# A change to a kernel

A Trainium2 kernel in raw Bass. Each change is traced through the code before it is run; then its result is given, and at the end why.

## The inputs

From the reference program:

~~~python
D_MODEL = 1024
BATCH = 1
SEQ = 512
DEPTH = 2
GRID_W = 64
CTX_LEN = 256
HEAD_DIM = 64
MIX_WIDTH = D_MODEL
ATT_WIDTH = MIX_WIDTH // 2
RET_WIDTH = MIX_WIDTH // 4
FOURIER_WIDTH = MIX_WIDTH - ATT_WIDTH - RET_WIDTH
ATT_Q_HEADS = ATT_WIDTH // HEAD_DIM
ATT_KV_HEADS = ATT_Q_HEADS // 4
ATT_GROUP = ATT_Q_HEADS // ATT_KV_HEADS
KV_WIDTH = ATT_KV_HEADS * HEAD_DIM
WINDOW = 128
BLOCK = 128
RET_HEADS = RET_WIDTH // HEAD_DIM
RET_CHUNK = 128
FOURIER_GROUPS = 4
FOURIER_DIM = FOURIER_WIDTH // FOURIER_GROUPS
PROJ_SIZES = (ATT_WIDTH, KV_WIDTH, KV_WIDTH, RET_WIDTH, RET_WIDTH, RET_WIDTH, RET_WIDTH, RET_WIDTH, FOURIER_WIDTH)
PROJ_WIDTH = ATT_WIDTH + 2 * KV_WIDTH + 5 * RET_WIDTH + FOURIER_WIDTH
D_FF = 4 * D_MODEL
N_MOD = 6
ROPE_BASE = 10000.0
EPS = 1e-6
NEG_INF = -1e30
kernel_name = 'hybrid_parallel_heads_dit_block'
_drawn_inputs = setup_inputs
def setup_inputs(seed: int = 0) -> dict:
    key = jax.random.key(seed)
    ks = jax.random.split(key, 20)
    f32 = jnp.float32
    def nrm(k, shape, scale):
        return jax.random.normal(k, shape, f32) * scale
    base_logit = jnp.asarray(np.log(2.0 ** (5 + np.arange(RET_HEADS)) - 1.0), f32)
    return {
        'x': nrm(ks[0], (BATCH, SEQ, D_MODEL), 1.0),
        'c': nrm(ks[1], (BATCH, D_MODEL), 1.0),
        'ctx': nrm(ks[2], (BATCH, CTX_LEN, D_MODEL), 1.0),
        'c_ctx': nrm(ks[3], (D_MODEL,), 1.0),
        'w_mod': nrm(ks[4], (DEPTH, D_MODEL, N_MOD * D_MODEL), 0.5 * D_MODEL ** -0.5),
        'b_mod': nrm(ks[5], (DEPTH, N_MOD * D_MODEL), 0.01),
        'norm1_g': 1.0 + nrm(ks[6], (DEPTH, D_MODEL), 0.01),
        'norm2_g': 1.0 + nrm(ks[7], (DEPTH, D_MODEL), 0.01),
        'w_in': nrm(ks[8], (DEPTH, D_MODEL, PROJ_WIDTH), D_MODEL ** -0.5),
        'w_out': nrm(ks[9], (DEPTH, MIX_WIDTH, D_MODEL), MIX_WIDTH ** -0.5),
        'q_norm_g': 1.0 + nrm(ks[10], (DEPTH, HEAD_DIM), 0.01),
        'k_norm_g': 1.0 + nrm(ks[11], (DEPTH, HEAD_DIM), 0.01),
        'attn_sink': nrm(ks[12], (DEPTH, ATT_Q_HEADS), 0.5),
        'ret_decay_logit': base_logit[None, None, :] + nrm(ks[13], (DEPTH, 2, RET_HEADS), 0.1),
        'ret_gn_g': 1.0 + nrm(ks[14], (DEPTH, RET_WIDTH), 0.01),
        'fourier_w': nrm(ks[15], (DEPTH, FOURIER_GROUPS, FOURIER_DIM, FOURIER_DIM), FOURIER_DIM ** -0.5),
        'w_ff1': nrm(ks[16], (DEPTH, D_MODEL, D_FF), D_MODEL ** -0.5),
        'w_ff2': nrm(ks[17], (DEPTH, D_FF, D_MODEL), D_FF ** -0.5),
    }
def setup_inputs(seed=0):
    import zlib
    import numpy as np
    out = dict(_drawn_inputs(seed))
    spreads = {}
    factors = {'norm1_g': 8.0,
     'norm2_g': 8.0,
     'q_norm_g': 8.0,
     'k_norm_g': 8.0,
     'attn_sink': 8.0,
     'ret_gn_g': 8.0}
    for name, (base, spread) in spreads.items():
        noise = np.random.default_rng([zlib.crc32(name.encode()), seed]).standard_normal(out[name].shape)
        drawn = base * np.exp(spread * noise) if base else spread * noise
        out[name] = jnp.asarray(drawn.astype(out[name].dtype))
    for name, factor in factors.items():
        out[name] = (out[name] * factor).astype(out[name].dtype)
    return out
~~~

## The kernel

This version passes the check below. Parts that the changes do not touch are left out, as marked.

~~~python
import concourse.bass as bass
from concourse import mybir
from contextlib import ExitStack
P = 128
D, DEPTH, LAT, CTX = 1024, 2, 512, 256
KT = D // P
NT, NL = (LAT + CTX) // P, LAT // P
COLS = LAT + CTX
HD = 64
FL, FC = LAT // 2 + 1, CTX // 2 + 1
GROUPS = [(0, 512), (512, 512), (1024, 512), (1536, 512), (2048, 256)]
DFF = 4096
# ... lines 13 to 19 left out
NMOD = 48
MCH = 512
NST = 5
# ... lines 23 to 39 left out
def build(nc, a):
# ... lines 41 to 57 left out
    (Xin, rows, maskf, modst), (Zs, Zc), (Pb, PTs, AO, klk, modat, matt, kh), (Hhi, Hlo, tmpt), (Shi, Slo), (Pq, Pk, Pr, Pg, Pu) = overlay(
        [("Xin", [P, NT, D], fp32), ("rows", [P, 2, P], fp32), ("maskf", [P, 2, P], fp32),
         ("modst", [P, NST, UE], fp32)],
        [("Zs", [P, 2, 2, LAT], fp32), ("Zc", [P, 2, 2, CTX], fp32)],
        [("Pb", [P, 2, 640], fp32), ("PTs", [P, 2, 640], fp32), ("AO", [P, 512], fp32), ("klk", [P, NT, 512], f32r),
         ("modat", [P, NSA, UE], fp32), ("matt", [P, 2, 2, MCH], fp32), ("kh", [P, 2, COLS], f32r)],
# ... lines 64 to 68 left out
    (Tb, Ab, sqb, _, macc), (outs,), (_, _, scr), (qT, kT, rqT, rkT) = overlay(
        [("Tb", [P, 2, COLS], fp32), ("Ab", [P, 2, COLS], fp32), ("sqb", [P, 2, COLS], fp32), ("skip_scr", [P, COLS], fp32),
         ("macc", [P, 2, 512], fp32)],
        [("outs", [P, NL, D], fp32)],
        [("skip_q", [P, 4, COLS], fp32), ("skip_k", [P, COLS], fp32), ("scr", [P, 3, 512], fp32)],
        [("qT", [P, 4, COLS], fp32), ("kT", [P, COLS], fp32), ("rqT", [P, 2, COLS], fp32), ("rkT", [P, 2, COLS], fp32)])
    raw = sb("raw", [P, 2, UE])
    (qs,), (W3,), (modraw,) = overlay([("qs", [P, 2, 2, 4, P], f32r)], [("W3", [P, 2, UE], f32r)], [("modraw", [P, 2, UE], fp32)])
# ... lines 77 to 94 left out
    csil = sb("csil", [P, KT, 2])
    modT = sb("modT", [P, DEPTH, NMOD, 2])
# ... lines 97 to 117 left out
    vm = sb("vm", [P, NT, 4])
    epst = sb("epst", [P, 1])
    def pb(name, n):
        return stack.enter_context(nc.psum_tensor(name, [P, n], fp32))
    psA, psB, psS = pb("psA", 1024), pb("psB", 1024), pb("psS", 1024)
# ... lines 123 to 129 stand in the diff
        kq_hi kl_ready kl_zero qb_hi qb_lo s_ready s_max s_exp pt_ready pt_evac pv_ready es_in es_out ao_ready aoT_ready aoT_hi aoT_lo
        lin_ready relu_done h_full h_hi h_lo resid_done prep_lg prep_e prep_act prep_w prep_wd prep_dm out_T out_a out_d
        act pool_init mask_ready""".split()
    S = {n: stack.enter_context(nc.semaphore(n)) for n in names}
    raw_in = [stack.enter_context(nc.semaphore(f"raw_in{i}")) for i in range(3)]
    mod_in = [stack.enter_context(nc.semaphore(f"mod_in{i}")) for i in range(2)]
    modat_in = [stack.enter_context(nc.semaphore(f"modat_in{i}")) for i in range(NSA)]
    modst_in = [stack.enter_context(nc.semaphore(f"modst_in{i}")) for i in range(NST)]
# ... lines 138 to 142 left out
    TT = [NT, NL]
    CW = [COLS, LAT]
    LATENT, CONTEXT, BOTH = (0, LAT), (LAT, COLS), (0, COLS)
    NORMS = [(0, 0, BOTH), (0, 1, LATENT), (0, 1, CONTEXT), (1, 0, LATENT), (1, 0, CONTEXT), (1, 1, LATENT)]
# ... lines 147 to 189 left out
    def kv_at(e):
        bank = (ps6[:, :], ps7[:, :], psS[:, 0:512], psS[:, 512:1024])[e // 2 % 4]
# ... lines 192 to 196 left out
    def kl_at(g):
        return klk[:, 3 * g:3 * g + 3, 256:512]
    NST_E = 2 * (NT - 1)
    Q_TR = [TR_FIRST[l] + TT[l] + 3 for l in range(DEPTH)]
    def norm_at(j):
        return (Tb, Ab)[j // 2 % 2][:, j % 2, :]
# ... lines 203 to 208 stand in the diff
        return S[a_lo_name(j)], 4 * n + j // 2 + 1
    TAIL0 = UP + UO + 63
    def in_tail(u):
        return TAIL0 <= u < BASE[1]
    def slot_of(u):
# ... lines 214 to 255 left out
    def _(sp):
        def w_load(u, slot, dst, src, first):
            if not first:
                sp.wait_ge(S["lo_done"], (slot_before(u) if isinstance(u, int) else u - 2) + 1)
            sp.dma_start(dst, src).then_inc(raw_in[slot], 16)
        def m_load(w, slot, dst, src):
            if not isinstance(w, int) or w > MOD0 + 1:
                sp.wait_ge(S["mod_used"], w - 1 - MOD0)
            sp.dma_start(dst, src).then_inc(mod_in[slot], 16)
        r8 = lambda slot: raw[:, slot, :].rearrange("p (k n) -> p k n", k=8)
        r2 = lambda slot: raw[:, slot, :].rearrange("p (k n) -> p k n", k=2)
# ... lines 267 to 270 left out
        def proj_src(l, u):
            g, part = u // 4, u % 4
            c0, n = GROUPS[g]
            k = 2 if n == 512 else 4
            v = a["w_in"][l].rearrange("(k p) n -> p k n", p=P)
            return v[:, part * k:(part + 1) * k, c0:c0 + n]
# ... lines 277 to 280 left out
        def tmp_load(l):
            for i, nme in enumerate(("q_norm_g", "k_norm_g")):
                sp.dma_start(qkg[:, i, :], a[nme][l].partition_broadcast(P)).then_inc(S["tmp_in"], 16)
            sp.dma_start(gng[:, :], a["ret_gn_g"][l].partition_broadcast(P)).then_inc(S["tmp_in"], 16)
            sp.dma_start(tmpt[:, 0:TMP_W], a["table"][:, T_TMP:TABLE]).then_inc(S["tmp_in"], 16)
            for pp in range(2):
                sp.dma_start(fw[:, pp, :], a["fourier_w"][l, 2 * pp:2 * pp + 2].rearrange("g c d -> (g c) d"))\
                    .then_inc(S["tmp_in"], 16)
        con = S["consts_in"]
# ... lines 290 to 295 left out
        def first_mod(i):
            if i >= NST:
                before = i - NST
                sp.wait_ge(S[("mod_first", "mod_pe")[before % 2]], before // 2 + 1)
            w = 8 * (1 - i % 2) + i // 2
            sp.dma_start(modst[:, i % NST, :].rearrange("p (k n) -> p k n", k=2), mod_src(0, w // 4, w % 4)).then_inc(modst_in[i % NST], 16)
        def x_load(half, sem):
            for t in range(NT):
                rows_ = a["x"][0, t * P:(t + 1) * P] if t < NL else a["ctx"][0, (t - NL) * P:(t - NL + 1) * P]
                sp.dma_start(Xin[:, t, half * 512:half * 512 + 512], rows_[:, half * 512:half * 512 + 512]).then_inc(S[sem], 16)
        for i in range(16):
            first_mod(i)
            if i == 2:
# ... lines 309 to 316 stand in the diff
        sp.dma_start(sinkb[:, :, :], a["attn_sink"].partition_broadcast(P)).then_inc(late_, 16)
        sp.dma_start(dlog[:, :, :], a["ret_decay_logit"].rearrange("l a h -> l (a h)").partition_broadcast(P)).then_inc(late_, 16)
        tmp_load(0)
        def beside(w):
            m_load(w, w % 2, m2(w % 2), mod_src(0, w // 4, w % 4))
        def amid(i):
            if i == 0:
                sp.wait_ge(S["g_cent"], NT)
            if i >= NSA:
                sp.wait_ge(S["mod_used"], MID + i - NSA + 1 - MOD0)
# ... lines 327 to 330 left out
        for l in range(DEPTH):
            u0 = BASE[l]
            for u in range(UP):
                dst = (r2 if u < 16 else r4)((u0 + u) % 2)
                if u0 + u >= 2:
                    w_load(u0 + u, (u0 + u) % 2, dst, proj_src(l, u), False)
# ... lines 337 to 359 left out
            def half(c, mod):
                for k in range(8):
                    u = uf + 4 + c * 8 + k
                    slot = (uf + k) % 2
# ... lines 364 to 367 left out
                    if mod:
                        slot = (MOD1 + k) % 2
# ... lines 370 to 388 left out
            for i, (w, c, k) in enumerate(last):
                u = uf + 60 + i
                x = raws[slot_of(u)]
                if u == TAIL0:
                    sp.wait_ge(S["mod_evac"], 24)
# ... lines 394 to 397 left out
        for t in range(NL):
            sp.wait_ge(S["out_a"] if t % 2 == 0 else S["out_d"], t // 2 + 1)
            sp.dma_start(a["out"][0, t * P:(t + 1) * P, :], outs[:, t, :]).then_inc(S["stored"], 16)
        sp.wait_ge(S["stored"], 16 * NL)
    @blk.gpsimd
    def _(pool):
# ... lines 404 to 416 left out
        def rotate(v, t, ready, out_sem):
# ... lines 418 to 422 left out
            nc.gpsimd.tensor_tensor(h4(tmp[:, 0:256]), h4(v), c.unsqueeze(1).to_broadcast([P, 4, HD]), ALU.mult).then_inc(S["rot_step"], 1)
            for f in range(2):
                nc.gpsimd.tensor_tensor(halves(tmp[:, 256:512])[:, :, f, :], halves(v)[:, :, 1 - f, :],
                                        sn[:, f, :].unsqueeze(1).to_broadcast([P, 4, HD // 2]), ALU.mult).then_inc(S["rot_step"], 1)
# ... lines 427 to 429 left out
        def norm(n):
            c0, c1 = NORMS[n][2]
            for j in range(1, KT, 2):
                pool.wait_ge(S["a_hi"], 8 * n + j + 1)
                nc.gpsimd.tensor_tensor(Alo[:, j, c0:c1], norm_at(j)[:, c0:c1], Ahi[:, j, c0:c1], ALU.subtract).then_inc(S["a_lo_odd"], 1)
        def low_stash(i):
            if i == 0:
                pool.wait_ge(S["mod_used"], MID + 8 - MOD0)
            if i == NSA:
                pool.wait_ge(S["modp_ready"], 7)
# ... lines 440 to 443 left out
        for l in range(DEPTH):
            if l == 0:
                norm(0)
                low_parts(2, 10)
                pool.wait_ge(S["late_in"], 64)
# ... lines 449 to 459 left out
            for j in range(NT - 1):
                for d in range(2):
                    t = WALK[d][j]
                    e = 2 * j + d
                    if t < NL:
                        pool.wait_ge(S["rk_ready"], l * NL + t + 1)
                    else:
                        pool.wait_ge(S["p_ready"], evac_index[l, 2, t])
                    nc.gpsimd.tensor_tensor(kz_at(e).rearrange("p (h d) -> p h d", h=4), Pr[:, t, 0:256].rearrange("p (h d) -> p h d", h=4),
                                            ZE[:, d, :].unsqueeze(2).to_broadcast([P, 4, HD]), ALU.mult).then_inc(S["kz_ready"], 1)
            def decayed_queries(t):
                if t >= 2:
                    pool.wait_ge(S["ret_ready"], l * NT + t - 1)
                for d in range(2):
                    nc.gpsimd.tensor_tensor(xq_at(t).rearrange("p (d q n) -> p d q n", d=2, q=2)[:, d], rqT[:, :, t * P:(t + 1) * P],
                                            XQ[:, d, :, :], ALU.mult).then_inc(S["xq_ready"], 1)
# ... lines 476 to 478 left out
            for t in range(TT[l]):
                pool.wait_ge(S["p_ready"], evac_index[l, 3, t])
                nc.gpsimd.tensor_tensor(Pg[:, t, :].rearrange("p (d n) -> p d n", d=2), Pg[:, t, :].rearrange("p (d n) -> p d n", d=2),
                                        gng[:, :].unsqueeze(1).to_broadcast([P, 2, 256]), ALU.mult).then_inc(S["gg_ready"], 1)
# ... lines 483 to 493 left out
            for t in range(TT[l]):
# ... lines 495 to 500 left out
                nc.gpsimd.tensor_tensor(c3, c3, gst[:, t % 3, 3, :].unsqueeze(2).to_broadcast([P, 8, HD]), ALU.mult).then_inc(S["g_gate"], 1)
# ... lines 502 to 524 left out
    def _(act):
        def hi(slot, round_, sem, value):
            act.wait_ge(raw_in[slot], round_ * 16 + 16)
            if sem is not None:
                act.wait_ge(S[sem], value)
            nc.scalar.activation(whis[slot], raws[slot], ACT.Copy).then_inc(S["hi_done"], 1)
        def hi_static(u):
            if u < UNITS:
                sem, value = unit_through(slot_before(u)) if u >= 2 else (None, 0)
                if u == TAIL0:
                    sem, value = "mod_used", MOD1 + 48 - MOD0
# ... lines 536 to 541 left out
        def hi_stash(i):
# ... lines 543 to 547 left out
            nc.scalar.activation(Shi[:, i, :], raw[:, u % 2, :], ACT.Copy).then_inc(S["hi_done"], 1)
        def stat_squares(n, m, ready, value):
            c0, c1 = NORMS[n][2]
# ... lines 551 to 555 left out
            nc.scalar.activation(sqb[:, m % 2, c0:c1], X[:, m, c0:c1], ACT.Square).then_inc(S["stat_sq"], 1)
        def norm_root(n):
            t0, t1 = NORMS[n][2][0] // P, NORMS[n][2][1] // P
            act.wait_ge(S["stat_done"], n + 1)
            sums = psS[:, t0:t1] if n else ssq[:, :, 0]
            nc.scalar.activation(rstd[:, 0, t0:t1], sums, ACT.Sqrt, scale=1.0 / D, bias=epst[:, 0:1]).then_inc(S["rt_sqrt"], 1)
        def norm_hi(n, k):
            l, g, span = NORMS[n]
            act.wait_ge(S["a_full"], 8 * n + k + 1)
            sh = modT[:, l, 24 * g + k, :]
            for dst in (Ahi[:, k, :], norm_at(k)) if k % 2 and n not in WIDE_LOW else (Ahi[:, k, :],):
                for c0, c1, s in columns_of(span):
                    last = nc.scalar.activation(dst[:, c0:c1], norm_at(k)[:, c0:c1], ACT.Identity, bias=sh[:, s:s + 1])
            last.then_inc(S["a_hi"], 1)
# ... lines 570 to 577 left out
        def prep_tables(l):
            act.wait_ge(S["prep_lg"], 4 * l + 4)
            act.wait_ge(S["tmp_in"], 96 * (l + 1))
# ... lines 581 to 591 left out
        act.wait_ge(S["par_ready"], 2)
        nc.scalar.activation(csil[:, :, :], parT[:, 32:48].rearrange("p (s k) -> p k s", s=2), ACT.Silu).then_inc(S["csil_ready"], 1)
        def x_copy(m):
            act.wait_ge(S["xT_ready"], m + 1)
            nc.scalar.activation(X[:, m, :], pair[m % 2][:, 0:COLS], ACT.Copy).then_inc(S["x_ready"], 1)
        def x_square(t):
            if t == 0:
                act.wait_ge(S["xa_in"], 16 * NT)
                act.wait_ge(S["xb_in"], 16 * NT)
            link(nc.scalar.activation(sq_junk, Xin[:, t, :], ACT.Square, accum_out=ssq[:, t, 0:1]))
        def row_copy(c):
# ... lines 603 to 630 stand in the diff
                if last_of_group:
                    g = u // 4
                    if g == 4:
                        act.wait_ge(S["prep_dm"], 2 * l + 2)
                    for j, (gg, t, w) in enumerate(tiles):
# ... lines 636 to 643 left out
                        if g == 2:
                            nc.scalar.activation(dst[:, 0:256], src[:, 0:256], ACT.Copy, scale=HD ** -0.5).then_inc(S["p_ready"], 1)
                            nc.scalar.activation(dst[:, 256:512], src[:, 256:512], ACT.Copy).then_inc(S["p_ready"], 1)
                        else:
                            nc.scalar.activation(dst, src, ACT.Silu if g == 3 else ACT.Copy).then_inc(S["p_ready"], 1)
# ... lines 649 to 654 stand in the diff
                if u == 1:
                    prep(l)
                if u == 2:
                    prep_tables(l)
                if u == 9:
                    act.wait_ge(S["qk_var"], l + 1)
                    nc.scalar.activation(srt[:, :, :], ssq[:, :, :], ACT.Sqrt).then_inc(S["qk_sqrt"], 1)
            if l == 0:
                act.wait_ge(S["rk_ready"], NL)
            for j, (kind, i) in enumerate(trs[l]):
# ... lines 665 to 668 left out
                elif kind == "k":
                    dst, src = kT[:, :], src[:, 0:COLS]
                else:
                    dst, src = (rqT if kind == "rq" else rkT)[:, i, 0:CW[l]], src[:, 0:CW[l]]
                nc.scalar.activation(dst, src, ACT.Copy).then_inc(S["tr_evac"], 1)
            act.wait_ge(S["mod_used"], DFT_FIRST[l] + NL - MOD0)
            za = psA[:, :].rearrange("p (a b) -> p a b", a=2)
            nc.scalar.activation(Zs[:, 0, :, 0:FL], za[:, :, 0:FL], ACT.Copy)
            nc.scalar.activation(Zs[:, 0, :, FL:LAT], za[:, :, LAT - FL:0:-1], ACT.Copy).then_inc(S["za_evac"], 1)
            if l == 0:
                act.wait_ge(S["mod_used"], DFT_FIRST[0] + NL + 1 - MOD0)
                for s in range(2):
                    zc = psS[:, s * 512:(s + 1) * 512].rearrange("p (a b) -> p a b", a=2)
                    nc.scalar.activation(Zc[:, s, :, 0:FC], zc[:, :, 0:FC], ACT.Copy)
                    nc.scalar.activation(Zc[:, s, :, FC:CTX], zc[:, :, CTX - FC:0:-1], ACT.Copy, scale=1.0 - 2 * s).then_inc(S["zc_evac"], 1)
            for g in range(2):
                for half_ in range(2):
                    nc.scalar.activation(kh[64 * half_:64 * half_ + 64, g, :], kT[64 * g:64 * g + 64, :], ACT.Copy).then_inc(S["kq_hi"], 1)
            def query_hi(b):
                if b >= 2:
                    act.wait_ge(S["s_ready"], ITEM_FIRST[l] + 8 * (b - 1))
                for g in range(2):
                    q = slice(64 * g, 64 * g + 64)
                    nc.scalar.activation(qs[q, b % 2, g, :, :], qT[q, :, b * P:(b + 1) * P], ACT.Copy).then_inc(S["qb_hi"], 1)
# ... lines 693 to 695 left out
            nc.scalar.activation(Ahi[:, 6:8, 0:LAT], psA[:, :].rearrange("p (a b) -> p a b", a=2), ACT.Copy).then_inc(S["y_hi"], 1)
            if l == 0:
                act.wait_ge(S["y_ready"], 2)
                nc.scalar.activation(Ahi[:, 6:8, LAT:COLS], psB[:, 0:512].rearrange("p (a b) -> p a b", a=2), ACT.Copy).then_inc(S["y_hi"], 1)
            def retention(s):
                if 1 <= s < TT[l] + 1:
# ... lines 702 to 705 left out
                    nc.scalar.activation(sq_at(t), psS[:, (t % 2) * 512:(t % 2) * 512 + 512], ACT.Square, scale=HD ** -0.5).then_inc(S["g_sq"], 1)
                    act.wait_ge(S["g_var"], r + 1)
                    nc.scalar.activation(gst[:, t % 3, 2, :], gst[:, t % 3, 1, :], ACT.Sqrt, bias=epst[:, 0:1]).then_inc(S["g_sqrt"], 1)
                if 3 <= s < TT[l] + 3:
                    t, r = s - 3, l * NT + s - 3
                    act.wait_ge(S["rT_ready"], r + 1)
                    nc.scalar.activation(Ahi[:, 4:6, t * P:(t + 1) * P], (ps6, ps7)[t % 2][:, 0:256].rearrange("p (a b) -> p a b", a=2), ACT.Copy).then_inc(S["rT_hi"], 1)
            def attention(s):
                if 2 <= s < n_items + 2:
# ... lines 715 to 719 left out
                    nc.scalar.activation(PTs[:, it % 2, 0:w], psS[:, 0:w], ACT.Copy).then_inc(S["pt_evac"], 1)
# ... lines 721 to 735 left out
                if s >= 12 and (s - 12) % 8 == 0 and (s - 12) // 8 < TT[l]:
                    b = (s - 12) // 8
                    act.wait_ge(S["aoT_ready"], l * NT + b + 1)
                    nc.scalar.activation(Ahi[:, 0:4, b * P:(b + 1) * P], (ps6, ps7)[b % 2][:, :].rearrange("p (a b) -> p a b", a=4), ACT.Copy).then_inc(S["aoT_hi"], 1)
# ... lines 740 to 747 left out
            def relu(f, hpar, p, k, value, span, at=0):
                c0, c1 = span
                act.wait_ge(S["lin_ready"], value)
                nc.scalar.activation(Tb[:, k % 2, c0:c1], pair[p][:, at + c0:at + c1], ACT.Relu).then_inc(S["relu_done"], 1)
                act.wait_ge(S["h_full"], f + 1)
                nc.scalar.activation(Hhi[:, hpar, k, c0:c1], Ab[:, k % 2, c0:c1], ACT.Copy).then_inc(S["h_hi"], 1)
# ... lines 754 to 821 left out
        for t in (0, 2):
            act.wait_ge(S["out_T"], t + 1)
            nc.scalar.activation(outs[:, t, :], pair[0][:, :], ACT.Copy).then_inc(S["out_a"], 1)
    @blk.vector
    def _(dve):
        V = nc.vector
# ... lines 828 to 834 left out
        def mod_op(used, w, wd, part, src, acc, kk, s):
            new = part == 0 and kk == 0
            if not new:
                if kk == 0 and s == 1:
                    if not isinstance(w, int) or w > 0:
                        dve.wait_ge(used, w)
                else:
                    dve.wait_ge(S["mod_step"], wd * 3 + (kk and s + 1))
            col = csil[:, 2 * part + kk, s:s + 1]
            if new:
                ins = V.tensor_scalar(acc[:, s, :], src[:, kk * MCH:(kk + 1) * MCH], col, None, ALU.mult)
            else:
                ins = V.scalar_tensor_tensor(out=acc[:, s, :], in0=src[:, kk * MCH:(kk + 1) * MCH], scalar=col,
                                             in1=acc[:, s, :], op0=ALU.mult, op1=ALU.add)
            ins.then_inc(used if kk and s else S["mod_step"], 1)
        def mod_unit(used, w, wd, part, src, acc):
            for kk in range(2):
                for s in range(2):
                    mod_op(used, w, wd, part, src, acc, kk, s)
        def mod_unit_lat(used, w, wd, part, src, acc):
            col = csil[:, 2 * part:2 * part + 2, 0:1]
            if part == 0:
                ins = V.tensor_scalar(acc[:, 0, :], src[:, 0:MCH], col[:, 0], None, ALU.mult)
            else:
                dve.wait_ge(used, w)
                ins = V.scalar_tensor_tensor(out=acc[:, 0, :], in0=src[:, 0:MCH], scalar=col[:, 0], in1=acc[:, 0, :], op0=ALU.mult, op1=ALU.add)
            ins.then_inc(S["mod_step"], 3)
# ... lines 862 to 871 stand in the diff
                            bc(bmodT[:, l, bass.ds(chunk * 4, 4)], 2, [P, 4, streams]), ALU.add).then_inc(S["mod_evac"], 1)
        def gain(l, k, t0=0, t1=KT):
            g, n = parT[:, 16 * k + 8 * l + t0:16 * k + 8 * l + t1], 1 if l == DEPTH - 1 and k else 2
            link(V.scalar_tensor_tensor(out=gs[:, l, k, t0:t1, 0:n], in0=modT[:, l, 24 * k + 8 + t0:24 * k + 8 + t1, 0:n], scalar=1.0,
                                        in1=bc(g, 2, [P, t1 - t0, n]), op0=ALU.add, op1=ALU.mult))
        def norm_root(n):
            t0, t1 = NORMS[n][2][0] // P, NORMS[n][2][1] // P
            dve.wait_ge(S["rt_sqrt"], n + 1)
            V.reciprocal(rstd[:, 1, t0:t1], rstd[:, 0, t0:t1]).then_inc(S["rstd_ready"], 1)
        def norm_low(n, j):
            l, k, span = NORMS[n]
            dve.wait_ge(S["a_hi"], 8 * n + j + 1)
            for c0, c1, s in columns_of(span):
                last = V.scalar_tensor_tensor(out=Alo[:, j, c0:c1], in0=norm_at(j)[:, c0:c1], scalar=modT[:, l, 24 * k + j, s:s + 1],
                                              in1=Ahi[:, j, c0:c1], op0=ALU.add, op1=ALU.subtract)
            last.then_inc(S[a_lo_name(j)], 1)
        def norm_full(n, j):
            l, k, span = NORMS[n]
            if j == 0:
                dve.wait_ge(S["rb_ready"], n + 1)
            if j >= 4 and j % 2:
# ... lines 893 to 899 stand in the diff
                    norm_low(n, j - 1)
                if j == KT - 1:
                    norm_low(n, j)
            elif j % 2:
                norm_low(n, j - 1)
        def norm(n):
            norm_root(n)
            for j in range(KT):
                norm_full(n, j)
        def sq_add(n, m):
            c0, c1 = NORMS[n][2]
# ... lines 911 to 913 left out
            V.tensor_tensor(sq_sums[:, c0:c1], sqb[:, 0, c0:c1] if m == 1 else sq_sums[:, c0:c1], sqb[:, m % 2, c0:c1], ALU.add).then_inc(S["sq_sum"], 1)
        def prep_logit(l):
            x = dlog[:, l, :]
            link(V.tensor_scalar(lgt[:, 0, 8:16], x, -1.0, None, ALU.mult))
            link(V.tensor_tensor(lgt[:, 0, 0:8], x, lgt[:, 0, 8:16], ALU.max), "prep_lg")
            link(V.tensor_scalar(lgt[:, 3, 8:16], x, 0.0, None, ALU.min))
        def prep_gains(l):
            dve.wait_ge(S["tmp_in"], 96 * (l + 1))
            for i in range(2):
                g = qkg[:, i, :]
                link(V.tensor_tensor(ropeg[:, :, 2 * i, :], rope[:, :, 0, :], bc(g, 1, [P, NL, HD]), ALU.mult))
                for f in range(2):
# ... lines 926 to 928 left out
                    for r in range(2):
                        link(V.tensor_tensor(o[:, :, r, f, :], s[:, :, r, f, :], bc(gsw[:, r, :], 1, [P, NL, 16]), ALU.mult))
# ... lines 931 to 935 left out
        def prep_masks(l):
            dve.wait_ge(S["prep_act"], 15 * (l + 1))
            for d in range(2):
                m = tmpt[:, (TMP_MPOS, TMP_MNEG)[d]:(TMP_MPOS, TMP_MNEG)[d] + P]
                link(V.tensor_tensor(decay[:, d, :, :], decay[:, d, :, :], bc(m, 1, [P, 4, P]), ALU.mult), "prep_dm")
        def fourier_copy(l):
            dve.wait_ge(S["prep_w"], l + 1)
            for s in range(2):
                q = slice(64 * s, 64 * s + 64)
                link(V.tensor_copy(WCS[q, :, :, 64 * s:64 * s + 64],
                                   ps7[q, 0:256].rearrange("p (a b c) -> p a b c", a=2, b=2)), "prep_wd")
        dve.wait_ge(S["pool_init"], 3)
        dve.wait_ge(S["rows_T"], 2)
        link(V.tensor_copy(bmodT[:, :, :].rearrange("p a b -> p (a b)"), ps7[:, 0:96]), "par_ready")
        link(V.tensor_copy(parT[:, :], ps7[:, 96:144]), "par_ready")
        dve.wait_ge(S["csil_ready"], 1)
# ... lines 952 to 979 stand in the diff
        link(V.tensor_copy(maskr[:, :, :], maskf[:, :, :]), "mask_ready")
        link(V.tensor_scalar(nsink[:, :, :], sinkb[:, :, :], -1.0, None, ALU.mult))
        def resid(l, chunk, m, p, value, span):
            dve.wait_ge(S["lin_ready"], value)
            for c0, c1, s in columns_of(span):
                last = V.scalar_tensor_tensor(out=X[:, m, c0:c1], in0=pair[p][:, c0:c1], scalar=modT[:, l, 8 * chunk + m, s:s + 1],
                                              in1=X[:, m, c0:c1], op0=ALU.mult, op1=ALU.add)
            last.then_inc(S["resid_done"], 1)
        def late(i, acc):
            w = LATE + i
            dve.wait_ge(mod_in[w % 2], 16 * mod_loads(w))
            mod_unit(S["mod_used"], w - MOD0, 28 + i, i % 4, modraw[:, w % 2, :], acc)
        for l in range(DEPTH):
# ... lines 993 to 995 left out
            def rotate(v, nh, C, Sn, r, out_sem):
                n, i = nh * HD, HD // (2 * r)
                v3 = v.rearrange("p (h d) -> p h d", h=nh)
                link(V.tensor_tensor(scr[:, 1, 0:n].rearrange("p (h d) -> p h d", h=nh), v3, bc(C, 1, [P, nh, HD]), ALU.mult))
# ... lines 1000 to 1005 left out
                link(V.tensor_tensor(v, scr[:, 1, 0:n], scr[:, 2, 0:n], ALU.add), out_sem)
# ... lines 1007 to 1022 left out
            def qk(t):
                for v, nh, c0, i, sem in ((Pq[:, t, :], 8, 0, 0, "q_ready"), (Pk[:, t, 0:P], 2, 8, 1, "k_ready")):
# ... lines 1025 to 1030 left out
                    else:
                        link(V.tensor_tensor(v3, v3, bc(qkg[:, i, :], 1, [P, nh, HD]), ALU.mult), sem)
# ... lines 1033 to 1042 left out
            for u in range(2, UP):
                if l == 0:
                    if u in (8, 12, 16):
                        mod_reduce(0, u // 4 + 2, u // 4)
                    if u == 4:
                        dve.wait_ge(*a_lo(0, KT - 1))
# ... lines 1049 to 1078 left out
            dve.wait_ge(S["mod_used"], DFT_FIRST[l] + NL - MOD0)
            zb = psB[:, :].rearrange("p (a b) -> p a b", a=2)
            V.tensor_copy(Zs[:, 1, :, 0:FL], zb[:, :, 0:FL])
            V.tensor_scalar(Zs[:, 1, :, FL:LAT], zb[:, :, LAT - FL:0:-1], -1.0, None, ALU.mult).then_inc(S["zb_evac"], 1)
            states(8, NST_E)
            dve.wait_ge(S["y_hi"], 2 * l + 1)
            V.tensor_tensor(Alo[:, 6:8, 0:LAT], psA[:, :].rearrange("p (a b) -> p a b", a=2), Ahi[:, 6:8, 0:LAT], ALU.subtract).then_inc(S["y_lo"], 1)
            if l == 0:
                dve.wait_ge(S["y_hi"], 2)
                V.tensor_tensor(Alo[:, 6:8, LAT:COLS], psB[:, 0:512].rearrange("p (a b) -> p a b", a=2), Ahi[:, 6:8, LAT:COLS], ALU.subtract).then_inc(S["y_lo"], 1)
# ... lines 1089 to 1093 left out
            def retention(s):
# ... lines 1095 to 1097 left out
                if s < TT[l]:
# ... lines 1099 to 1102 left out
                    for d in range(2):
                        V.tensor_tensor(md_at(t, d).rearrange("p (s n) -> p s n", s=2), pair[t % 2][:, :].rearrange("p (s n) -> p s n", s=2)[:, :, 0:256],
                                        decay[:, d, :, :].rearrange("p (s q) n -> p s (q n)", s=2), ALU.mult).then_inc(S["md_ready"], 1)
                if 1 <= s < TT[l] + 1:
# ... lines 1107 to 1112 left out
                    V.tensor_tensor(cent_at(t), psS[:, (t % 2) * 512:(t % 2) * 512 + 512], Pg[:, t, :], ALU.mult).then_inc(S["g_cent"], 1)
# ... lines 1114 to 1129 left out
            def attention(s):
# ... lines 1131 to 1137 left out
                if s >= 11 and (s - 11) % 8 == 0 and (s - 11) // 8 < TT[l]:
                    b = (s - 11) // 8
                    dve.wait_ge(S["pv_ready"], ITEM_FIRST[l] + 8 * b + 8)
                    V.tensor_tensor(AO[:, :].rearrange("p (h d) -> p h d", h=8), (ps6, ps7)[b % 2][:, :].rearrange("p (h d) -> p h d", h=8),
                                    bc(es[:, :], 2, [P, 8, HD]), ALU.mult).then_inc(S["ao_ready"], 1)
# ... lines 1143 to 1169 left out
            def hidden(f, hpar, k, span):
                c0, c1 = span
                dve.wait_ge(S["relu_done"], f + 1)
                V.tensor_tensor(Ab[:, k % 2, c0:c1], Tb[:, k % 2, c0:c1], Tb[:, k % 2, c0:c1], ALU.mult).then_inc(S["h_full"], 1)
                dve.wait_ge(S["h_hi"], f + 1)
                V.tensor_tensor(Hlo[:, hpar, k, c0:c1], Ab[:, k % 2, c0:c1], Hhi[:, hpar, k, c0:c1], ALU.subtract).then_inc(S["h_lo"], 1)
            lin, hid = LIN_FF[l], HID[l]
            if l == 0:
                for m in range(KT):
# ... lines 1179 to 1183 left out
                    if m == 5:
                        mod_reduce(0, 9, 7)
                        dve.wait_ge(S["mod_evac"], 10)
# ... lines 1187 to 1248 left out
            if l == 0:
# ... lines 1250 to 1255 left out
                dve.wait_ge(S["mod_evac"], 24)
# ... lines 1257 to 1272 left out
                for ms, js in (((0, 1), (0, 1, 2)), ((2, 3), (3, 4, 5, 6)), ((4, 5), (7,)), ((6, 7), ())):
                    for m in ms:
                        context(m)
                    for j in js:
                        norm_full(3, j)
            else:
# ... lines 1279 to 1282 left out
                for m in range(KT):
                    resid(1, 5, m, m % 2, lin + 88 + m + 1, LATENT)
        for t in (1, 3):
            dve.wait_ge(S["out_T"], t + 1)
            V.tensor_copy(outs[:, t, :], pair[1][:, :]).then_inc(S["out_d"], 1)
    @blk.tensor
    def _(pe):
# ... lines 1290 to 1301 stand in the diff
        def token_sums(n, squares, first, last_):
            ts = token_tiles(n)
            for t in ts:
                ins = mm(psS[:, t:t + 1], squares[:, t * P:(t + 1) * P], ones[:, :], start=(first and t == ts[0]), stop=(last_ and t == ts[-1]))
            return ins
# ... lines 1307 to 1311 left out
        def spread(n):
            pe.wait_ge(S["rstd_ready"], n + 1)
            for t in token_tiles(n):
                last = tr(ps6[:, t * P:(t + 1) * P] if t < NL else ps7[:, (t - NL) * P:(t - NL + 1) * P], rstd[:, 1, t:t + 1].to_broadcast([P, P]))
            last.then_inc(S["rb_ready"], 1)
        def fourier_weights(l):
            pe.wait_ge(S["tmp_in"], 96 * (l + 1))
            for s in range(2):
                for q in range(2):
                    last = mm(ps7[:, (2 * s + q) * HD:(2 * s + q + 1) * HD], tmpt[:, TMP_C + s * P:TMP_C + (s + 1) * P], fw[:, q, :], start=True, stop=True)
            last.then_inc(S["prep_w"], 1)
        def keep_clock(bank, n):
            for i in range(n):
                mm(bank[:, 0:512], Whi[:, 0, 0:P], Whi[:, 0, 0:512], start=True, stop=True)
        pe.wait_ge(S["consts_in"], 6 * 16)
        tr(ps7[:, 0:96], rows[0:96, 0, :], 96).then_inc(S["rows_T"], 1)
        tr(ps7[:, 96:144], rows[0:48, 1, :], 48).then_inc(S["rows_T"], 1)
        pe.wait_ge(S["csil_ready"], 1)
        maccs = [macc[:, :, :], Tb[:, :, 0:MCH]]
        def first_mod(i):
# ... lines 1332 to 1344 stand in the diff
                pe.wait_ge(S["xa_in"], 16 * NT)
            if m == 4:
                pe.wait_ge(S["xb_in"], 16 * NT)
            if m >= 2:
                pe.wait_ge(S["x_ready"], m - 1)
            for t in range(NT):
                last = tr(pair[m % 2][:, t * P:(t + 1) * P], Xin[:, t, m * P:(m + 1) * P])
            last.then_inc(S["xT_ready"], 1)
        for i in range(4):
            first_mod(i)
            x_turn(2 * i)
# ... lines 1356 to 1368 stand in the diff
            if l:
                pe.wait_ge(S["prep_wd"], 4)
            for u in range(UP):
                g = u // 4
                n = GROUPS[g][1]
                nk = 2 if n == 512 else 4
                part = u % 4
                parts = 4 if n == 512 else 2
                uu = u0 + u
# ... lines 1378 to 1385 stand in the diff
                        stats(4)
                    if part == 0 and g > 0:
                        prev = max(gg for gg, tt, _ in tiles if tt == t and gg < g) if any(tt == t and gg < g for gg, tt, _ in tiles) else None
                        if prev is not None:
                            pe.wait_ge(S["p_ready"], evac_index[l, prev, t])
                    for kk in range(nk):
                        k = part * nk + kk
                        if t == 0 and g == 0:
                            pe.wait_ge(*a_lo(3 * l, k))
                        if l and t == NL and g == 1:
                            pe.wait_ge(*a_lo(4, k))
                        if w < n:
                            cs = slice(kk * n, kk * n + w)
                        else:
                            cs = slice(kk * n, (kk + 1) * n)
                        ah, al = Ahi[:, k, t * P:(t + 1) * P], Alo[:, k, t * P:(t + 1) * P]
                        wh, wl = Whi[:, uu % 2, cs], Wlo[:, uu % 2, cs]
                        first, fin = part == 0 and kk == 0, part == parts - 1 and kk == nk - 1
                        out = tokbank[t][:, 0:w]
                        mm(out, ah, wh, start=first, stop=False)
                        mm(out, ah, wl, start=False, stop=False)
                        last = mm(out, al, wh, start=False, stop=fin)
                    if t == here[-1][0]:
                        last.then_inc(S["unit_done"], 1)
                    elif part == parts - 1:
# ... lines 1411 to 1416 stand in the diff
                    pe.wait_ge(S["prep_wd"], 2)
                    pe.wait_ge(S["mod_evac"], c)
                    mod_sums(S["mod_used"], 4 * c + 3 - MOD0, 4 * c - 5, maccs[c % 2])
            pe.wait_ge(S["p_ready"], max(v for (ll, _, _), v in evac_index.items() if ll == l))
            tb = [[0, 0, 0, 0], [NT, NT, NL, NL]][l]
            for j, (kind, i) in enumerate(trs[l]):
# ... lines 1423 to 1425 left out
                if kind == "q":
                    pe.wait_ge(S["q_ready"], tb[0] + i + 1)
                    for q in range(4):
                        last = tr(dst[:, q * P:(q + 1) * P], Pq[:, i, q * P:(q + 1) * P])
                elif kind == "k":
                    pe.wait_ge(S["k_ready"], tb[1] + NT)
                    for t in range(NT):
                        last = tr(dst[:, t * P:(t + 1) * P], Pk[:, t, 0:P])
                else:
                    pe.wait_ge(S["rq_ready"], tb[2] + NL)
                    pe.wait_ge(S["rk_ready"], tb[3] + NL)
# ... lines 1437 to 1453 left out
            if l == 0:
                pe.wait_ge(S["mod_evac"], 7)
            key_values(0, 8)
            for k in range(NL):
# ... lines 1458 to 1463 left out
                last.then_inc(S["mod_used"], 1)
            if l == 0:
# ... lines 1466 to 1474 left out
                last.then_inc(S["mod_used"], 1)
# ... lines 1476 to 1491 left out
            def retention(s):
                if s < TT[l]:
# ... lines 1494 to 1497 left out
                    for h in range(4):
                        q = slice(64 * (h % 2), 64 * (h % 2) + 64)
                        c0 = 512 * (h % 2) + P * (h // 2)
                        last = mm(pair[t % 2][:, c0:c0 + P], rkT[q, h // 2, tc], rqT[q, h // 2, tc], start=True, stop=True)
                    last.then_inc(S["sc_ready"], 1)
                if 1 <= s < TT[l] + 1:
                    t, r = s - 1, l * NT + s - 1
                    pe.wait_ge(S["md_ready"], 2 * r + 2)
                    for d in range(2):
                        for h in range(4):
                            c0 = (t % 2) * 512 + d * 256 + h * HD
# ... lines 1509 to 1511 left out
                if s < TT[l]:
# ... lines 1513 to 1518 left out
                    for d in range(2):
                        for q in range(2):
                            c0 = (t % 2) * 512 + d * 256 + q * P
# ... lines 1522 to 1626 left out
            for u in range(UO):
# ... lines 1628 to 1633 left out
                if l == 0 and u < 2:
                    pe.wait_ge(S["mod_evac"], 7 + u)
                    mod_sums(S["mod_used"], MID - MOD0 + 4 * u + 3, 20 + 4 * u + 3, matt[:, u])
                if l == 0 and u == 5:
                    pe.wait_ge(S["mod_evac"], 9)
                    mod_sums(S["mod_used"], LATE - MOD0 + 3, 31, macc)
            if l == 0:
                for u in range(UO):
# ... lines 1642 to 1646 left out
                    if u == 2:
                        pe.wait_ge(S["mod_evac"], 10)
# ... lines 1649 to 1664 left out
            for k in range(1 + l, 4):
# ... lines 1666 to 1671 left out
                if l == 0 and k == 2:
                    pe.wait_ge(*a_lo(2, KT - 2))
                    pe.wait_ge(*a_lo(2, KT - 1))
                    pe.wait_ge(S["mod_evac"], 10)
# ... lines 1676 to 1679 left out
            def ff2(c, par, k, uu, slot, span):
                pe.wait_ge(S["lo_done"], uu + 1)
                for o in range(2):
# ... lines 1683 to 1690 left out
                    tile(pair[m % 2], (Whi[:, slot, :], Wlo[:, slot, :]), offs, Hhi[:, par], Hlo[:, par], span).then_inc(S["lin_ready"], 1)
            def half(c, par, streams, span=rows_all):
                for k in range(8):
                    uu = uf + 4 + c * 8 + k
                    slot = (uf + k) % 2
                    if k < 4:
# ... lines 1697 to 1700 left out
                        tile(pair[k % 2], (Whi[:, slot, :], Wlo[:, slot, :]), k8, Ahi, Alo, rows_all).then_inc(S["lin_ready"], 1)
                    else:
                        ff2(c, par, k - 4, uu, slot, span)
                    if streams and k in (4, 7):
                        second = k == 7
                        pe.wait_ge(S["mod_evac"], c * 2 + 10 + second)
                        j = 7 if second else 3
                        mod_sums(S["mod_used"], c * 8 + MOD1 - 8 - MOD0 + j, c * 8 + 32 + j, macc, streams)
                    if l == 0 and not streams and k == 4:
                        pe.wait_ge(S["mod_evac"], 11)
                        mod_sums(S["mod_used"], LATE - MOD0 + 11, 39, macc)
            if l == 0:
# ... lines 1713 to 1718 left out
                for k in range(4):
# ... lines 1720 to 1726 left out
                    if k == 1:
                        pe.wait_ge(S["mod_evac"], 24)
# ... lines 1729 to 1838 left out
~~~

## The check

Each version is built for the chip and then run in the instruction-level simulator with its race detector on. The run must end, and the outputs must be finite and agree with the reference within bounds. A version can fail by a data race, a semaphore race, a deadlock, NaN or inf, wrong values, a read of memory that it has not written, or a refusal by the build. The simulator fills memory that was never written with NaN and refuses most reads of bytes that still belong to an earlier tile.

## Change 1, to the kernel above

~~~diff
--- before.py
+++ after.py
@@ -123,7 +123,7 @@
     pair = [psA, psB]
     ps6, ps7 = pb("ps6", 512), pb("ps7", 512)
     tokbank = [psA[:, 0:512], psA[:, 512:1024], psB[:, 0:512], psB[:, 512:1024], psS[:, 0:512], psS[:, 512:1024]]
-    names = """consts_in late_in xa_in xb_in row_copied row_turned tmp_in stored rows_T par_ready csil_ready mod_pe mod_first mod_used mod_step modp_ready mod_red mod_evac xT_ready x_ready
+    names = """consts_in late_in xa_in xb_in rb_copied row_copied row_turned tmp_in stored rows_T par_ready csil_ready mod_pe mod_first mod_used mod_step modp_ready mod_red mod_evac xT_ready x_ready
         stat_sq stat_done sq_sum rt_sqrt rstd_ready rb_ready dve a_full a_hi a_lo_even a_lo_odd hi_done lo_done unit_done proj_ready p_ready qk_var qk_sqrt
         q_ready k_ready rq_ready rk_ready tr_ready tr_evac za_evac zb_evac zc_evac y_ready y_hi y_lo
         kz_ready kv_ready st_ready sc_ready md_ready sd_zero xq_ready gg_ready rot_step ret_ready g_cent g_sq g_gate g_var g_sqrt g_inv v_sum v_ready ro_ready rT_ready rT_hi rT_lo
@@ -203,6 +203,7 @@
     sq_sums = Ab[:, 0, :]
     sq_flat = sqb[:, :, :].rearrange("p a b -> p (a b)")
     sq_junk, mod_row = sq_flat[:, 0:D], sq_flat[0:2, D:D + MCH]
+    mod_acc = modraw[:, 0, :].rearrange("p (s n) -> p s n", s=2)
     def a_lo_name(j):
         return ("a_lo_even", "a_lo_odd")[j % 2]
     def a_lo(n, j):
@@ -309,8 +310,9 @@
                 x_load(0, "xa_in")
             if i == 4:
                 x_load(1, "xb_in")
-            if i in (11, 13):
-                w_load(i // 2 - 5, i // 2 - 5, r2(i // 2 - 5), proj_src(0, i // 2 - 5), True)
+            if i == 7:
+                for u in range(2):
+                    w_load(u, u, r2(u), proj_src(0, u), True)
         late_ = S["late_in"]
         sp.dma_start(maskf[:, :, :], a["table"][:, T_MPREV:T_MPREV + 2 * P].rearrange("p (a b) -> p a b", a=2)).then_inc(late_, 16)
         sp.dma_start(rope[:, :, :, :].rearrange("p a b c -> p (a b c)"), a["table"][:, T_ROPE:T_TMP]).then_inc(late_, 16)
@@ -603,28 +605,34 @@
             act.wait_ge(S["mod_pe"], 4 * c + 4)
             if c:
                 act.wait_ge(S["row_turned"], c)
-            nc.scalar.activation(mod_row, psS[0:2, 512 * c:512 * c + 512], ACT.Copy).then_inc(S["row_copied"], 1)
-        for m in range(5):
+            nc.scalar.activation(mod_row, (psS[0:2, 0:512], ps6[0:2, :])[c], ACT.Copy).then_inc(S["row_copied"], 1)
+        for m in range(4):
             x_copy(m)
         x_square(0)
+        x_copy(4)
+        x_square(1)
         x_copy(5)
-        x_square(1)
         row_copy(0)
+        x_square(2)
         x_copy(6)
-        x_square(2)
+        x_square(3)
         x_copy(7)
-        for t in (3, 4, 5):
+        for t in (4, 5):
             x_square(t)
         nc.scalar.activation(warm[:, :], epst[:, :], ACT.Sqrt).then_inc(S["stat_done"], 1)
         norm_root(0)
         hi_static(0)
         hi_static(1)
+        for k in range(2):
+            norm_hi(0, k)
+        act.wait_ge(S["rb_ready"], 1)
+        nc.scalar.activation(sq_flat[:, 0:LAT], ps6[:, :], ACT.Copy)
+        nc.scalar.activation(sq_flat[:, LAT:COLS], ps7[:, 0:COLS - LAT], ACT.Copy).then_inc(S["rb_copied"], 1)
+        for k in range(2, 4):
+            norm_hi(0, k)
         row_copy(1)
         for l in range(DEPTH):
             u0, uf = BASE[l], BASE[l] + UP + UO
-            if l == 0:
-                for k in range(KT):
-                    norm_hi(0, k)
             tiles = proj_tiles(l)
             for u in range(UP):
                 last_of_group = (u % 4 == 3) if u < 16 else (u == 17)
@@ -649,6 +657,9 @@
                 if l and u == 0:
                     norm_root(4)
                 hi_static(u0 + u + 2)
+                if l == 0 and u == 0:
+                    for k in range(4, KT):
+                        norm_hi(0, k)
                 if l and u < 2:
                     for k in range(4 * u, 4 * u + 4):
                         norm_hi(4, k)
@@ -862,10 +873,10 @@
             dve.wait_ge(S["mod_step"], wd * 3 + 3)
             V.scalar_tensor_tensor(out=acc[:, 0, :], in0=src[:, MCH:2 * MCH], scalar=col[:, 1], in1=acc[:, 0, :], op0=ALU.mult, op1=ALU.add)\
                 .then_inc(used, 1)
-        def mod_reduce(l, chunk, g, streams=2, banks=(ps6[:, :], ps7[:, :])):
+        def mod_reduce(l, chunk, g, streams=2):
             dve.wait_ge(S["modp_ready"], g + 1)
             for s in range(streams):
-                V.tensor_reduce(modT[:, l, bass.ds(chunk * 4, 4), s], banks[s].rearrange("p (t k) -> p t k", t=4),
+                V.tensor_reduce(modT[:, l, bass.ds(chunk * 4, 4), s], (ps6, ps7)[s][:, :].rearrange("p (t k) -> p t k", t=4),
                                 axis=AX, op=ALU.add).then_inc(S["mod_red"], 3 - streams)
             dve.wait_ge(S["mod_red"], g * 2 + 2)
             V.tensor_tensor(modT[:, l, bass.ds(chunk * 4, 4), 0:streams], modT[:, l, bass.ds(chunk * 4, 4), 0:streams],
@@ -893,7 +904,7 @@
                 dve.wait_ge(*a_lo(n, j - 4))
             for c0, c1, s in columns_of(span):
                 last = V.scalar_tensor_tensor(out=norm_at(j)[:, c0:c1], in0=X[:, j, c0:c1], scalar=gs[:, l, k, j, s:s + 1],
-                                              in1=(ps6, ps7)[s][:, 0:c1 - c0], op0=ALU.mult, op1=ALU.mult)
+                                              in1=sq_flat[:, c0:c1] if n == 0 and j >= 4 else (ps6, ps7)[s][:, 0:c1 - c0], op0=ALU.mult, op1=ALU.mult)
             last.then_inc(S["a_full"], 1)
             if n in WIDE_LOW:
                 if j:
@@ -952,28 +963,29 @@
         maccs = [macc[:, :, :], Tb[:, :, 0:MCH]]
         def start(i):
             dve.wait_ge(modst_in[2 * i % NST], 16 * (2 * i // NST + 1))
-            mod_unit(S["mod_first"], i, i, i % 4, modst[:, 2 * i % NST, :], (macc[:, :, :], Ab[:, :, 0:MCH])[i // 4])
+            mod_unit(S["mod_first"], i, i, i % 4, modst[:, 2 * i % NST, :], (macc[:, :, :], mod_acc)[i // 4])
         def shifts(c):
             dve.wait_ge(S["row_turned"], c + 1)
-            V.tensor_tensor(modT[:, 0, 4 * c:4 * c + 4, :], psS[:, 512 * c:512 * c + 8].rearrange("p (t s) -> p t s", t=4),
+            V.tensor_tensor(modT[:, 0, 4 * c:4 * c + 4, :], (psS[:, 0:8], ps6[:, 0:8])[c].rearrange("p (t s) -> p t s", t=4),
                             bc(bmodT[:, 0, 4 * c:4 * c + 4], 2, [P, 4, 2]), ALU.add).then_inc(S["mod_evac"], 1)
-        for i in range(6):
+        for i in range(5):
             start(i)
         mod_reduce(0, 2, 0)
         shifts(0)
-        start(6)
-        norm_root(0)
-        start(7)
         dve.wait_ge(S["mod_evac"], 2)
         gain(0, 0, 0, 4)
+        norm_root(0)
+        dve.wait_ge(S["x_ready"], KT)
+        for j in range(4):
+            norm_full(0, j)
+        for i in range(5, 8):
+            start(i)
         shifts(1)
-        dve.wait_ge(S["x_ready"], KT)
-        norm_full(0, 0)
-        norm_full(0, 1)
-        mod_reduce(0, 3, 1, 2, (psS[:, 0:512], psS[:, 512:1024]))
+        mod_reduce(0, 3, 1)
         dve.wait_ge(S["mod_evac"], 4)
         gain(0, 0, 4, 8)
-        for j in range(2, KT):
+        dve.wait_ge(S["rb_copied"], 1)
+        for j in range(4, KT):
             norm_full(0, j)
         link(V.tensor_copy(identr[:, :], ident[:, :]), "mask_ready")
         dve.wait_ge(S["late_in"], 64)
@@ -1290,12 +1302,12 @@
         mm = nc.tensor.matmul
         def tr(out, in_, n=P):
             return nc.tensor.transpose(out, in_, ident[0:n, 0:n])
-        def mod_sums(used, w, wd, acc, streams=2, banks=(ps6[:, :], ps7[:, :])):
+        def mod_sums(used, w, wd, acc, streams=2):
             pe.wait_ge(used, w + 1)
             pe.wait_ge(S["mod_step"], wd * 3 + 3)
             for s in range(streams):
                 for t in range(4):
-                    last = tr(banks[s][:, t * P:(t + 1) * P], acc[:, s, t * P:(t + 1) * P])
+                    last = tr((ps6, ps7)[s][:, t * P:(t + 1) * P], acc[:, s, t * P:(t + 1) * P])
             last.then_inc(S["modp_ready"], 1)
         def token_tiles(n):
             return range(NORMS[n][2][0] // P, NORMS[n][2][1] // P)
@@ -1332,13 +1344,13 @@
             c, part, slot = i // 4, i % 4, (2 * i + 1) % NST
             pe.wait_ge(modst_in[slot], 16 * ((2 * i + 1) // NST + 1))
             for kk in range(2):
-                last = mm(psS[0:2, 512 * c:512 * c + 512], csil[:, 2 * part + kk, :], modst[:, slot, kk * MCH:(kk + 1) * MCH],
+                last = mm((psS[0:2, 0:512], ps6[0:2, :])[c], csil[:, 2 * part + kk, :], modst[:, slot, kk * MCH:(kk + 1) * MCH],
                           start=(part == 0 and kk == 0), stop=(part == 3 and kk == 1))
             last.then_inc(S["mod_pe"], 1)
         def turn_row(c):
             pe.wait_ge(S["row_copied"], c + 1)
             for t in range(4):
-                last = tr(psS[:, 512 * c + 2 * t:512 * c + 2 * t + 2], mod_row[:, t * P:(t + 1) * P], 2)
+                last = tr((psS, ps6)[c][:, 2 * t:2 * t + 2], mod_row[:, t * P:(t + 1) * P], 2)
             last.then_inc(S["row_turned"], 1)
         def x_turn(m):
             if m == 0:
@@ -1356,13 +1368,8 @@
             x_turn(2 * i + 1)
         turn_row(0)
         mod_sums(S["mod_first"], 3, 3, macc)
-        for i in range(4, 8):
-            first_mod(i)
         pe.wait_ge(S["mod_evac"], 2)
         spread(0)
-        turn_row(1)
-        pe.wait_ge(S["mod_evac"], 3)
-        mod_sums(S["mod_first"], 7, 7, Ab, 2, (psS[:, 0:512], psS[:, 512:1024]))
         for l in range(DEPTH):
             u0, uf = BASE[l], BASE[l] + UP + UO
             tiles = proj_tiles(l)
@@ -1378,8 +1385,10 @@
                 pe.wait_ge(S["lo_done"], uu + 1)
                 here = [(t, w) for gg, t, w in tiles if gg == g]
                 for t, w in here:
-                    if l == 0 and u == 0 and t == NL:
-                        pe.wait_ge(S["mod_evac"], 4)
+                    if l == 0 and u == 1 and t == 3:
+                        turn_row(1)
+                        pe.wait_ge(S["mod_evac"], 3)
+                        mod_sums(S["mod_first"], 7, 7, mod_acc)
                     if l and u == 0 and t == 1:
                         pe.wait_ge(S["resid_done"], RES[1])
                     if l and u == 0 and t == 2:
@@ -1411,6 +1420,11 @@
                         last.then_inc(S["proj_ready"], 1)
                 if l and u == 0:
                     spread(4)
+                if l == 0 and u == 0:
+                    pe.wait_ge(S["a_full"], 4)
+                    pe.wait_ge(S["rb_copied"], 1)
+                    for i in range(4, 8):
+                        first_mod(i)
                 if l == 0 and u == 4:
                     fourier_weights(0)
                 for c in ([u // 4 + 3] if l == 0 and u in (7, 11, 15) else []):
~~~

### Trace

1. Hunks in order.
- Names: adds semaphore `rb_copied`.
- `mod_acc`: a view of `modraw[:, 0, :]`.
- SP: raw units 0 and 1 load at i == 7 instead of i = 11, 13.
- ACT: `row_copy(1)` reads `ps6[0:2]`; the x_squares are reordered; `norm_hi` splits into 0-1, 2-3 and 4-7; ps6/ps7 are copied into `sq_flat[:, 0:768]`.
- ACT loop: `norm_hi` 4..7 runs after `hi_static(2)`.
- DVE: `mod_reduce` loses `banks`; `norm_full` n = 0, j >= 4 reads `sq_flat`; start/shifts/gain are reordered; chunk 3 goes to `mod_acc` and chunk 1 to ps6.
- PE: `mod_sums` loses `banks`; chunk 1 of `first_mod` and `turn_row` goes to ps6; the chunk-1 work moves to the end of u = 0 and to u = 1, t == 3; the wait `mod_evac` 4 at t == NL goes.

2. Does removing `mod_evac` 4 expose psS? At u = 0 the tiles t = 4, 5 write psS banks 0 and 1. Earlier psS users are now only chunk 0: `first_mod(0..3)`, `row_copy(0)`, `turn_row(0)`, `shifts(0)`. The PE waits `mod_evac` 2 before `spread(0)`, and the two increments are `mod_reduce(0, 2, 0)` and `shifts(0)`. Bank 1 has no early user left. Closed by `pe.wait_ge(S["mod_evac"], 2)`.

3. ps6/ps7 life. `mod_sums` (first 3) writes, `mod_reduce` reads, and `spread(0)` follows `mod_evac` 2. Readers of the spread are `norm_full(0, 0..3)` and the ACT copies. The PE then executes `pe.wait_ge(S["a_full"], 4)` and `rb_copied` 1 before `first_mod(4)` writes ps6. `norm_full(0, 4..7)` takes `sq_flat`, filled under `rb_copied`. `turn_row(1)` waits `row_copied` 2, so the ACT read is over; `mod_sums` waits `mod_evac` 3, so `shifts(1)` is over. `fourier_weights(0)` writes ps7 at u = 4, but u = 2 already needs `a_lo(0, 4)`, which follows `mod_reduce(0, 3, 1)` on DVE. Write ordering holds.

4. Can ACT and DVE read ps6 together? ACT copies after `norm_hi(0, 1)`, which needs `a_full` 2, while DVE may run `norm_full(0, 2)`. Nothing orders those two reads. The Trainium skill's PSUM page says that reads by two engines of one bank and quadrant collide on silicon. No bytes change, so it is not a read/write race; whether the check's detector counts read against read cannot be settled from the lines. This remains an open risk.

5. Deadlock over modst (NST = 5). SP load 12 waits `mod_pe` 4, load 13 waits `mod_first` 5, load 14 waits `mod_pe` 5, load 15 waits `mod_first` 6. DVE runs start 0..4 first, so load 13 goes. `mod_pe` 5 is `first_mod(4)` after u = 0, using load 9 (slot 4), which waited `mod_pe` 2. `start(5)` uses load 10 (`mod_first` 3), `start(6)` uses load 12, `start(7)` uses load 14. `first_mod(6)` uses load 13 and `first_mod(7)` load 15. PE u = 0 needs raw units 0 and 1, now issued at i = 7 before load 14 blocks. At the old i = 11, 13 they would also precede load 14. No cycle.

6. Deadlock over the first units. u = 0 needs `a_lo(0, 0)` and `a_lo(0, 1)`; u = 1 also needs `a_lo(0, 2)` and `a_lo(0, 3)`. DVE `norm_full(0, 1)` performs `norm_low(0, 0)` after `a_hi` 1; ACT gives `a_hi` 1, 2 before its copies and 3, 4 after them, without needing PE beyond `rb_ready`. The odd ones come from Pool `norm(0)` at `a_hi` 2 and 4. ACT then waits `mod_pe` 8 in `row_copy(1)`, which the PE gives after u = 0. DVE start 5..7, `shifts(1)`, PE `mod_sums`, `mod_reduce`, gain and `norm_full` 4..7 follow. ACT waits `unit_done` 1 for `hi_static(2)`, given at u = 0, then runs `norm_hi` 4..7. The chain moves.

7. Does u = 0 or u = 1 wait on a `lo_done` produced after `norm(0)`? Pool calls `low_parts(2, 10)` after `norm(0)`, and the DVE loop starts at u = 2, so units 0 and 1 are lowered elsewhere; those lines are left out. If they ran after `norm(0)`, u = 0 would hang. Nothing printed puts them there, and the printed argument 2 leaves the first two outside that call.

8. `mod_acc` bytes. UE is 1024 (eight chunks of 128, or two of 512), so [P, 2, 512] fits slot 0. `start(4)` writes with `new` before any accumulation reads it, per s, so no stale read. The overlay partners `qs` and `W3` are written much later. The load into `modraw` slot 0 by `m_load` has no wait for w up to MOD0 + 1. From `mod_sums(S["mod_used"], 4 * c + 3 - MOD0, ...)` with c = 4 at u = 7, the first such w is consistent with 16. It is called through `beside(w)` in left-out lines of the unit loop. After `w_load(4)` it would be behind `lo_done` 3, whose unit 2 comes after `norm(0)` on Pool or after the norm on DVE, thus after the PE has read `mod_acc`. Issued at u = 2 or 3 it would race. The placing line is not printed.

9. `sq_flat` bytes. `sq_junk` is 0:1024 and `mod_row` is 1024:1536; the new copy takes 0:768, disjoint from `mod_row`. x_squares are linked on ACT and precede `norm_root(0)`. PE reads `mod_row` in `turn_row(0)` before `row_copy(1)` rewrites it, behind `row_turned` 1. The aliases `scr` (sqb[1] on) and `kT` (sqb[0]) are written by projection work that follows `norm_full(0, 7)`. `columns_of` gives 0:512 and 512:768, matching the absolute columns of the copy.

10. Why not Ab any more? `norm_at(2)` and `norm_at(3)` lie in Ab, now live before start 5..7 end; `mod_acc` avoids them. `macc` is read by PE before `modp_ready` 1 and not rewritten by start 4..7. `norm_hi(0, 4)` to `norm_hi(0, 7)` read modT columns 4..7, written by `shifts(1)` ahead of `a_full` 5. Gains 0..3 come from chunk 2, gains 4..7 from chunk 3 after `mod_evac` 4.

11. Operands are legal: PSUM is reached by PE, ACT and DVE only; `norm_full` n = 0, j >= 4 reads SBUF throughout, with operands starting at partition 0.

12. Forecast. All printed waits close. The riskiest new access is `mod_acc` in `modraw` slot 0 against the first `beside` load, ordered only if that load sits behind `lo_done` 3; next are the concurrent ACT and DVE reads of ps6. Neither is shown to fail, so a pass is the likelier outcome, with a race as the main alternative.

Verdict before the run: it passes the check (chance of passing: 63 in 100).

### Result

The version failed with a data race.

~~~text
PsumBankConflict: PSUM bank conflict (core 0): DVE READ(ps7) and the earlier Activation READ(ps7) both use PSUM bank 7, partitions 0-31, and nothing orders them: the earlier instruction is Activation instruction #29 and engine DVE is only synchronized with Activation instructions through #23.
Prior Instruction I-1119 : ACT Activation out=[dt.float32@sqb_set+512:[[1536, 128], [1, 256]]] in=[dt.float32@ps7_set:[[512, 128], [1, 256]], 0, 1, 0] func=ActivationFunctionType.Copy  update:S[rb_copied]++1
Current Instruction I-3042 : DVE TensorScalarPtr out=[dt.float32@Ab_set+512:[[1536, 128], [1, 256]]] in=[dt.float32@X_set+2048:[[6144, 128], [1, 256]], dt.float32@gs_set+5:[[64, 128], [1, 1]], dt.float32@ps7_set:[[512, 128], [1, 256]]] op0=AluOpType.mult reverse0=False op1=AluOpType.mult reverse1=False apply_transpose=False is_tensor_scalar_addr=False is_scalar_tensor_tensor=True is_tensor_tensor_scan=False negate_second_output=False 
~~~

## Trying a fix

Step 4 found this: X_set+2048 is 2·768+512, so I-3042 is `norm_full(0, 2)` reading ps7 beside Activation #29, the second copy; #28 on ps6 is open alike. The copies must wait for `norm_full(0, 3)`, the last PSUM reader, hence `a_full` 4.

~~~diff
--- before.py
+++ after.py
@@ -627,4 +627,5 @@
             norm_hi(0, k)
         act.wait_ge(S["rb_ready"], 1)
+        act.wait_ge(S["a_full"], 4)
         nc.scalar.activation(sq_flat[:, 0:LAT], ps6[:, :], ACT.Copy)
         nc.scalar.activation(sq_flat[:, LAT:COLS], ps7[:, 0:COLS - LAT], ACT.Copy).then_inc(S["rb_copied"], 1)
~~~

`a_full` 4 follows every DVE read of the spread in ps6 and ps7, and later DVE reads of both banks follow `rb_copied` through the PE. No cycle appears: `norm_full(0, 3)` raises `a_full` before `norm_low(0, 2)` waits for `a_hi` 3, and `a_hi` 1 and 2 precede the copies. The remaining risk is `mod_acc` against the first `modraw` load, whose place is left out. Chance of passing: 77 in 100.

The patched version passed the check.

The pass confirms that the added wait removes the reported bank conflict; the patched version was not run on a chip. The patch cures the fault with one needed edge and keeps the rest of the change. It gives up the overlap of ACT's copies with `norm_full(0, 2)` and `norm_full(0, 3)`, and makes `pe.wait_ge(S["a_full"], 4)` redundant beside `rb_copied`. The run reported no race on `mod_acc`.

## Why change 1 failed

The rule comes from the message and the Trainium skill's PSUM page: two engines on one bank and quadrant must be ordered, reads included. Before the change DVE was the spread's sole reader, so no such pair existed. A chip would be harmed too if the reads overlapped: the page measures ScalarE-read with VectorE-read raising `PSUM_COLLISION` and returning mostly wrong data (this kernel not run on a chip).

The trace in hindsight. Step 4 found the pair of reads on ps6, which stands open just like the reported pair on ps7, and noted that nothing orders it. It then said "it is not a read/write race" and left the checker's view open, although the rule it had just quoted includes reads against reads. The last step's "Neither is shown to fail" gave no weight to the missing order that step 4 had established, and the ranking put `mod_acc` above it. Step 5 also gives two waits wrongly: by `first_mod(i)` on SP, load 9 waits `mod_first` 3 and load 10 waits `mod_pe` 3, not `mod_pe` 2 and `mod_first` 3; its finding of no cycle does not depend on this.

Step 3's "Write ordering holds" was true but answered a narrower question than the bank rule asks. The `mod_acc` suspicion of step 8 was not borne out: the patched version leaves `mod_acc` in `modraw` slot 0 and passed, although the left-out lines still hide which wait orders the first load. The copy into `sq_flat` of step 9 also stands unchanged in the patched version.

To carry over. When a change lets a second engine read or write a PSUM bank, look for an order, by one semaphore or through a chain of them, between each pair of accesses by the two engines to the same bank and quadrant, reads against reads included, and treat a missing one as a bank conflict.
